# A change to a kernel

A Trainium2 kernel in Tile for eight cores. Each change is traced through the code before it is run; then its result is given, and at the end why.

## The inputs

From the reference program:

~~~python
D_MODEL = 1024
BATCH = 1
SEQ = 1024
DEPTH = 1
MEM_TOKENS = 256
N_MEM_HEADS = 4
DH_MEM = 128
MEM_WIDTH = N_MEM_HEADS * DH_MEM
N_DIFF_HEADS = 8
DH_DIFF = 64
DIFF_Q_WIDTH = N_DIFF_HEADS * 2 * DH_DIFF
DIFF_V_WIDTH = N_DIFF_HEADS * 2 * DH_DIFF
Q_BLOCK = 128
POOL_WINDOWS = (2, 4, 8, 16)
POOL_GROUPS = len(POOL_WINDOWS)
POOL_GROUP_WIDTH = 128
POOL_WIDTH = POOL_GROUPS * POOL_GROUP_WIDTH
N_BRANCHES = 3
IN_COLS = 2 * DIFF_Q_WIDTH + DIFF_V_WIDTH + POOL_WIDTH + MEM_WIDTH + N_BRANCHES * D_MODEL
D_FF = 2816
CONV_WIDTH = 3
NORM_EPS = 1e-6
kernel_name = "hybrid_diffattn_pool_memxattn_convffn"
_drawn_inputs = setup_float32
def setup_float32(seed: int = 0) -> dict:
    key = jax.random.key(0)
    ks = jax.random.split(key, 24)
    def nrm(k, shape, scale):
        return jax.random.normal(k, shape, jnp.float32) * scale
    def gain(k, n):
        return 1.0 + nrm(k, (DEPTH, n), 0.05)
    return {
        "x": nrm(ks[0], (BATCH, SEQ, D_MODEL), 1.0),
        "mem": nrm(ks[1], (BATCH, MEM_TOKENS, D_MODEL), 1.0),
        "norm_mix_pre": gain(ks[2], D_MODEL),
        "w_in": nrm(ks[3], (DEPTH, D_MODEL, IN_COLS), D_MODEL ** -0.5),
        "lambda_q1": nrm(ks[4], (DEPTH, DH_DIFF), 0.1),
        "lambda_k1": nrm(ks[5], (DEPTH, DH_DIFF), 0.1),
        "lambda_q2": nrm(ks[6], (DEPTH, DH_DIFF), 0.1),
        "lambda_k2": nrm(ks[7], (DEPTH, DH_DIFF), 0.1),
        "subln_g": gain(ks[8], 2 * DH_DIFF),
        "w_attn_branch": nrm(ks[9], (DEPTH, DIFF_V_WIDTH, D_MODEL), DIFF_V_WIDTH ** -0.5),
        "pool_w": nrm(ks[10], (DEPTH, POOL_GROUPS, POOL_GROUP_WIDTH, POOL_GROUP_WIDTH), POOL_GROUP_WIDTH ** -0.5),
        "pool_scale": gain(ks[11], POOL_WIDTH),
        "w_pool_branch": nrm(ks[12], (DEPTH, POOL_WIDTH, D_MODEL), POOL_WIDTH ** -0.5),
        "norm_mem": gain(ks[13], D_MODEL),
        "w_mem_kv": nrm(ks[14], (DEPTH, D_MODEL, 2 * MEM_WIDTH), D_MODEL ** -0.5),
        "w_mem_branch": nrm(ks[15], (DEPTH, MEM_WIDTH, D_MODEL), MEM_WIDTH ** -0.5),
        "w_out": nrm(ks[16], (DEPTH, D_MODEL, D_MODEL), D_MODEL ** -0.5),
        "norm_mix_post": gain(ks[17], D_MODEL),
        "norm_ffn_pre": gain(ks[18], D_MODEL),
        "w_up": nrm(ks[19], (DEPTH, D_MODEL, 2 * D_FF), D_MODEL ** -0.5),
        "conv_w": nrm(ks[20], (DEPTH, CONV_WIDTH, 2 * D_FF), CONV_WIDTH ** -0.5),
        "conv_b": nrm(ks[21], (DEPTH, 2 * D_FF), 0.02),
        "w_down": nrm(ks[22], (DEPTH, D_FF, D_MODEL), D_FF ** -0.5),
        "norm_ffn_post": gain(ks[23], D_MODEL),
    }
def setup_float32(seed=0):
    import zlib
    import numpy as np
    out = dict(_drawn_inputs(seed))
    spreads = {}
    factors = {'lambda_k1': 17.188,
     'lambda_q2': 20.771,
     'norm_mem': 8.0,
     'conv_b': 3.316,
     'subln_g': 8.0,
     'pool_scale': 8.0}
    for name, (base, spread) in spreads.items():
        noise = np.random.default_rng([zlib.crc32(name.encode()), seed]).standard_normal(out[name].shape)
        drawn = base * np.exp(spread * noise) if base else spread * noise
        out[name] = __import__('jax').numpy.asarray(drawn.astype(out[name].dtype))
    for name, factor in factors.items():
        out[name] = (out[name] * factor).astype(out[name].dtype)
    return out
def setup_inputs():
    return {k: jnp.asarray(v).astype(jnp.bfloat16) for k, v in setup_float32(0).items()}
~~~

## The kernel

This version passes the check below. Parts that the changes do not touch are left out, as marked.

~~~python
from concourse import bass, mybir
from concourse.masks import make_identity
BF = mybir.dt.bfloat16
F32 = mybir.dt.float32
ALU = mybir.AluOpType
ACTF = mybir.ActivationFunctionType
AX = mybir.AxisListType
S, D, EPS = 1024, 1024, 1e-6
KB = D // 128
PAD = 18
WIN = 146
HW = 130
SLOT = 196
DFF = 2816
NEG = -1.0e30
def input_shard_spec():
    return {}
def kernel(tc, ins, outs):
    nc = tc.nc
    pid = nc.partition_id()
    groups = [list(range(8))]
    DEP = mybir.DependencyInfo(mybir.DependencyClass.Sync, mybir.DependencyReason.DATA)
    ORD = mybir.DependencyInfo(mybir.DependencyClass.NoSync, mybir.DependencyReason.DATA)
    def after(b, a, info=DEP):
        tc.add_manual_dep(b.ins, a.ins.name, info, reason="kernel order")
# ... lines 26 to 34 left out
    V, A, G, T, SY = nc.vector, nc.scalar, nc.gpsimd, nc.tensor, nc.sync
    from contextlib import ExitStack
    with ExitStack() as st:
        cst = st.enter_context(tc.tile_pool(name="cst", bufs=1))
        wts = st.enter_context(tc.tile_pool(name="wts", bufs=9))
        sm = st.enter_context(tc.tile_pool(name="sm", bufs=4))
        psg = st.enter_context(tc.tile_pool(name="psg", bufs=2, space=bass.MemoryType.PSUM))
        psf = st.enter_context(tc.tile_pool(name="psf", bufs=1, space=bass.MemoryType.PSUM))
        psh = st.enter_context(tc.tile_pool(name="psh", bufs=1, space=bass.MemoryType.PSUM))
        p1 = ExitStack()
        ph1 = p1.enter_context(tc.tile_pool(name="ph1", bufs=1))
        pe = ExitStack()
        xst = pe.enter_context(tc.tile_pool(name="xst", bufs=1))
        wmk = ph1.tile([128, 2, KB, 128], BF, name="wmk")
        wmq = ph1.tile([128, KB, 128], BF, name="wmq")
        hGm = ph1.tile([128, 8, KB, 32], BF, name="hGm")
        memT = ph1.tile([128, KB, 256], BF, name="memT")
        qT = ph1.tile([128, S], BF, name="qT")
        kT = ph1.tile([128, S], BF, name="kT")
        v = ph1.tile([128, 8, 128], BF, name="v")
        bias = ph1.tile([128, 1024], F32, name="bias")
        ob = ph1.tile([128, 8, 128], BF, name="ob")
        kTm = ph1.tile([128, 256], BF, name="kTm")
        vm = ph1.tile([128, 2, 128], BF, name="vm")
        qTm = ph1.tile([128, 512], BF, name="qTm")
        Pm = ph1.tile([128, 4, 256], BF, name="Pm")
        PTm = ph1.tile([128, 2, 512], BF, name="PTm")
        wu_p = ph1.tile([128, KB, 512], BF, name="wu_p")
        hw = ph1.tile([128, KB, WIN], BF, name="hw")
        u = ph1.tile([128, 4, WIN], F32, name="u")
        cnt = ph1.tile([128, 32], F32, name="cnt")
        cnt0 = ph1.tile([128, 32], F32, name="cnt0")
        ic = ph1.tile([128, 4, HW], F32, name="ic")
        ic0 = ph1.tile([128, 4, 32], F32, name="ic0")
        pp = ph1.tile([128, 4, HW], BF, name="pp")
        wsum = [ph1.tile([128, 4, WIN], F32, name=f"ws{g}") for g in range(2)]
        ptm = ph1.tile([128, HW], F32, name="ptm")
        snd = ph1.tile([128, 8, SLOT], BF, name="snd")
        wg = ph1.tile([128, KB, 384], BF, name="wg")
        hG = [ph1.tile([128, 8, 4, 128], BF, name=f"hG{p}") for p in range(2)]
        snd2 = ph1.tile([128, 8, 3, HW], BF, name="snd2")
        mh = pid // 2
        half = pid % 2
        xo = cst.tile([128, D], BF, name="xo")
        SY.dma_start(out=xo[:], in_=x[bass.ds(pid * 128, 128), :])
        xm = cst.tile([64, D], BF, name="xm")
        gcA = cst.tile([16, 128], BF, name="gcA")
        V.memset(xm[:], 0.0)
        A.dma_start(out=gcA[0:8, :], in_=ins["norm_mix_pre"][0, :].rearrange("(b p) -> b p", p=128))
        A.dma_start(out=gcA[8:16, :], in_=ins["norm_mem"][0, :].rearrange("(b p) -> b p", p=128))
        SY.dma_start(out=xm[0:PAD, :], in_=x[bass.ds((pid * 128 + 1024 - PAD) % 1024, PAD), :])
        SY.dma_start(out=xm[32:64, :], in_=ins["mem"][0, bass.ds(pid * 32, 32), :])
        ident = cst.tile([128, 128], BF, name="ident")
        make_identity(nc, ident[:])
        mhalf = cst.tile([128, 1], F32, name="mhalf")
        G.memset(mhalf[:], -0.5)
        i8 = cst.tile([128, 8], F32, name="i8")
        G.iota(i8[:], pattern=[[1, 8]], base=0, channel_multiplier=0, allow_small_or_imprecise_dtypes=True)
        epst = cst.tile([128, 1], F32, name="epst")
        V.memset(epst[:], EPS)
        warm = sm.tile([128, 1], F32, name="warm")
        A.activation(warm[:], epst[:], ACTF.Exp)
        wqkv = xst.tile([128, 3, KB, 128], BF, name="wqkv")
        for j in range(3):
            SY.dma_start(out=wqkv[:, j], in_=w_in[:, :, bass.ds(pid * 128 + j * 1024, 128)])
        def rstd_col(ss, scale, name, eps=EPS):
            if eps is not None:
                a = sm.tile([128, 1], F32, name=name + "_a", tag="rs_a")
                G.tensor_scalar(a[:], ss, scale, eps, op0=ALU.mult, op1=ALU.add)
                ss = a[:]
            b = sm.tile([128, 1], F32, name=name + "_b", tag="rs_b")
            G.tensor_tensor(b[:], ss, mhalf[:], op=ALU.pow)
            return b
        hmask = cst.tile([128, 1], F32, name="hmask")
        V.tensor_scalar(hmask[:], i8[:, bass.ds(pid, 1)], 1.0, None, op0=ALU.min)
        gcp = cst.tile([128, 16], F32, name="gcp")
        tp = psh.tile([128, 1024], BF, name="tpva", tag="h")
        T.transpose(tp[:, 0:16], gcA[:], ident[0:16, 0:16])
        A.copy(gcp[:], tp[:, 0:16])
        jk = xn = xst.tile([128, D], BF, name="xn")
        ssa = sm.tile([128, 2], F32, name="ssa")
# ... lines 116 to 118 left out
        var = sm.tile([128, 1], F32, name="var")
        V.scalar_tensor_tensor(var[:], ssa[:, 0:1], 1.0 / D, ssa[:, 1:2], op0=ALU.mult, op1=ALU.add)
        rso = sm.tile([128, 1], F32, name="rso")
        G.tensor_tensor(rso[:], var[:], mhalf[:], op=ALU.pow)
        V.tensor_scalar(xn[:], xo[:], rso[:], None, op0=ALU.mult)
        tpx = psg.tile([128, KB, 128], BF, name="tpx", tag="g")
        for k in range(KB):
            T.transpose(tpx[:, k], xn[:, k * 128:(k + 1) * 128], ident[:])
        gx = gcp[:, 0:8].unsqueeze(2)
        gm = gcp[:, 8:16].unsqueeze(2)
        hs = [xst.tile([128, 4, 128], BF, name=f"hs{p}") for p in range(2)]
        hm_s = xst.tile([128, KB, 32], BF, name="hm_s")
        V.tensor_tensor(hs[0][:], tpx[:, 0:4], gx[:, 0:4].broadcast_to([128, 4, 128]), op=ALU.mult)
        for k in range(4, 8):
            last = A.activation(hs[1][:, k - 4], tpx[:, k], ACTF.Copy, scale=gcp[:, k:k + 1])
        ssm = sm.tile([64, 1], F32, name="ssm")
        jm = xmn = xst.tile([64, D], BF, name="xmn")
        z = V.tensor_tensor_reduce(jm[:], xm[:], xm[:], 1.0 / D, EPS, op0=ALU.mult, op1=ALU.add, accum_out=ssm[:])
        after(z, last)
        rsm = sm.tile([64, 1], F32, name="rsm")
        G.tensor_tensor(rsm[:], ssm[:], mhalf[0:64, :], op=ALU.pow)
        V.tensor_scalar(rsm[0:32, :], rsm[0:32, :], hmask[0:32, :], None, op0=ALU.mult)
        V.tensor_scalar(xmn[:], xm[:], rsm[:], None, op0=ALU.mult)
        tpm = psg.tile([128, KB, 64], BF, name="tpm", tag="g")
        for k in range(KB):
            T.transpose(tpm[:, k], xmn[:, k * 128:(k + 1) * 128], ident[0:64, 0:64])
        V.tensor_tensor(hm_s[:], tpm[:, :, 32:64], gm.broadcast_to([128, KB, 32]), op=ALU.mult)
        with tc.collective(replica_groups=groups, shared_outs=[hG[0][:], hG[1][:], hGm[:]], sems=3) as cc:
            for p, (dst, src) in enumerate(((hG[0], hs[0]), (hG[1], hs[1]), (hGm, hm_s))):
                cc.remote_dma_broadcast_einops(dst[:].rearrange("p r k t -> p r (k t)"), src[:].rearrange("p k t -> p (k t)"),
                                               remote_sem=cc.sems[p], repeat="R p f -> S p R f")
            for p, dst in enumerate((hG[0], hG[1], hGm)):
                cc.wait_inc(cc.sems[p], 16, acquire=[dst[:]])
            trig = cc.triggers[1]
        V.tensor_tensor(hw[:, :, 0:PAD], tpm[:, :, 0:PAD], gx.broadcast_to([128, KB, PAD]), op=ALU.mult)
        for p in range(2):
            V.tensor_copy(hw[:, 4 * p:4 * p + 4, PAD:WIN], hs[p][:])
        bulk = []
        def load(out, in_, first=None, cuts=1):
            n = out.shape[1]
            for c in range(cuts):
                a, b = n * c // cuts, n * (c + 1) // cuts
                d = SY.dma_start(out=out[:, a:b], in_=in_[:, a:b])
                if first is not None and c == 0:
                    after(d, first)
                if len(bulk) >= 4:
                    after(d, bulk[-4])
                bulk.append(d)
# ... lines 167 to 170 left out
        lamv = cst.tile([128, 4, 64], BF, name="lamv")
        for j, nm in enumerate(("lambda_q1", "lambda_k1", "lambda_q2", "lambda_k2")):
            after(SY.dma_start(out=lamv[:, j], in_=ins[nm][0:1, :].broadcast_to([128, 64])), trig)
        gcol = cst.tile([128, 128], BF, name="gcol")
        z = G.memset(gcol[:], 0.0)
        after(z, last)
        rows = {}
        r = 0
        for nm, src, n in (
            ("subln", ins["subln_g"][0, :], 1),
            ("mix_post", ins["norm_mix_post"][0, :], 8),
            ("ffn_pre", ins["norm_ffn_pre"][0, :], 8),
            ("pool_scale", ins["pool_scale"][0, :], 4),
            ("conv_b", ins["conv_b"][0, :], 44),
# ... lines 185 to 189 left out
        pw = cst.tile([128, 4, 128], BF, name="pw")
        load(pw[:], ins["pool_w"][0, :, :, :].rearrange("g c d -> c g d"))
        cwr = cst.tile([44, 3, 128], BF, name="cwr")
        after(SY.dma_start(out=cwr[:], in_=ins["conv_w"][0, :, :].rearrange("j (b p) -> b j p", p=128)), trig)
        rcv = cst.tile([128, 8, SLOT], BF, name="rcv")
        rcv2 = cst.tile([128, 24, HW], BF, name="rcv2")
        rcv2v = rcv2[:].rearrange("p (r j) f -> p r j f", r=8)
        slt = cst.tile([128, 8], F32, name="slt")
# ... lines 198 to 200 left out
        sl = cst.tile([128, 1], F32, name="sl")
# ... lines 202 to 210 left out
        ones = cst.tile([128, 128], BF, name="ones")
# ... lines 212 to 214 left out
        ps_s = pss.enter_context(tc.tile_pool(name="pss", bufs=2, space=bass.MemoryType.PSUM))
        pqk = [ps_s.tile([128, 1024], F32, name=f"pqk{j}", tag="S") for j in range(2)]
        for p in range(2):
            for j in range(2):
                for kk in range(4):
                    for hh in range(2):
                        T.matmul(pqk[j][:, hh * 512:(hh + 1) * 512].rearrange("p (r t) -> p r t", r=4),
                                 lhsT=wqkv[:, j, 4 * p + kk, :], rhs=hG[p][:, 4 * hh:4 * hh + 4, kk],
                                 start=(p == 0 and kk == 0), stop=(p == 1 and kk == 3))
        A.activation(qT[:], pqk[0][:], ACTF.Copy, scale=0.125)
        V.tensor_copy(kT[:], pqk[1][:])
        for grp in (1, 0):
            ps = psg.tile([128, 4, 128], F32, name=f"psv{grp}", tag="g")
            for i in range(4):
                for k in range(KB):
                    T.matmul(ps[:, i, :], lhsT=hG[k // 4][:, grp * 4 + i, k % 4], rhs=wqkv[:, 2, k, :],
                             start=(k == 0), stop=(k == KB - 1))
            if grp:
                A.copy(v[:, grp * 4:(grp + 1) * 4, :], ps[:])
            else:
                vev = V.tensor_copy(v[:, grp * 4:(grp + 1) * 4, :], ps[:])
        lj = xst.tile([128, 64], F32, name="lj")
        ls = cst.tile([128, 2], F32, name="ls")
# ... lines 238 to 240 left out
        le = cst.tile([128, 2], F32, name="le")
        A.activation(le[:], ls[:], ACTF.Exp)
        nlam = cst.tile([128, 1], F32, name="nlam")
        V.scalar_tensor_tensor(nlam[:], le[:, 1:2], -0.2, le[:, 0:1], op0=ALU.add, op1=ALU.subtract)
        gc = cst.tile([128, 128], F32, name="gc")
        tp = psh.tile([128, 1024], BF, name="tpv", tag="h")
        z = T.transpose(tp[:, 0:128], gcol[:], ident[:])
        after(z, vev)
        V.tensor_copy(gc[:], tp[:, 0:128])
        def col(nm, b):
            return gc[:, rows[nm] + b:rows[nm] + b + 1]
        def cols(nm, b0, b1, w):
            return gc[:, rows[nm] + b0:rows[nm] + b1].unsqueeze(2).broadcast_to([128, b1 - b0, w])
        sub8 = cst.tile([128, 1], F32, name="sub8")
# ... lines 255 to 257 left out
        att = pss.enter_context(tc.tile_pool(name="att", bufs=2, reuse_waits="tile"))
        oss = sm.tile([128, 8], F32, name="oss")
        Pt, Lt = {}, {}
        def scores(i):
            W = 128 * (i + 1)
            l = sm.tile([128, 2], F32, name=f"l{i}", tag="l")
            Ps, Ss = [], []
            for c in range(2):
                Ss.append(ps_s.tile([128, 1024], F32, name=f"S{i}{c}", tag="S"))
            for a in range(0, W, 512):
                b = min(W, a + 512)
                for c in range(2):
                    T.matmul(Ss[c][:, a:b], lhsT=qT[c * 64:(c + 1) * 64, i * 128:(i + 1) * 128],
                             rhs=kT[c * 64:(c + 1) * 64, a:b], start=True, stop=True)
            for c in range(2):
                t = att.tile([128, 1024], F32, name=f"t{i}{c}", tag="t")
                nm = sm.tile([128, 1], F32, name=f"nm{i}{c}", tag="nm")
                V.tensor_tensor_reduce(t[:, 0:W], Ss[c][:, 0:W], bias[:, 896 - 128 * i:1024], -1.0, 3.0e38,
                                       op0=ALU.add, op1=ALU.min, accum_out=nm[:])
                P = att.tile([128, 1024], BF, name=f"P{i}{c}", tag=f"P{c}")
                A.activation(P[:, 0:W], t[:, 0:W], ACTF.Exp, bias=nm[:], scale=-1.0, accum_out=l[:, c:c + 1])
                Ps.append(P)
            Pt[i], Lt[i] = Ps, l
        def values(i):
            Ps, l = Pt[i], Lt[i]
            rc = sm.tile([128, 2], F32, name=f"rc{i}", tag="rc")
            V.reciprocal(rc[:], l[:])
            dg = att.tile([128, 2, 128], BF, name=f"dg{i}", tag="dg")
            V.tensor_scalar(dg[:, 0], ident[:], rc[:, 0:1], None, op0=ALU.mult)
            V.tensor_scalar(dg[:, 1], ident[:], rc[:, 1:2], nlam[:], op0=ALU.mult, op1=ALU.mult)
            AT = att.tile([128, 8, 128], BF, name=f"AT{i}", tag="AT")
            for q0 in range(0, i + 1, 4):
                q1 = min(i + 1, q0 + 4)
                ps = psg.tile([128, 4, 128], F32, name=f"psat{i}{q0}", tag="g")
                for kb in range(q0, q1):
                    T.matmul(ps[:, kb - q0], lhsT=Ps[0][:, kb * 128:(kb + 1) * 128], rhs=dg[:, 0], start=True, stop=False)
                    T.matmul(ps[:, kb - q0], lhsT=Ps[1][:, kb * 128:(kb + 1) * 128], rhs=dg[:, 1], start=False, stop=True)
                if i % 2 == 0 or q0:
                    A.copy(AT[:, q0:q1], ps[:, 0:q1 - q0])
                else:
                    V.tensor_copy(AT[:, q0:q1], ps[:, 0:q1 - q0])
            o = psg.tile([128, 512], F32, name=f"o{i}", tag="g")
            for kb in range(i + 1):
                T.matmul(o[:, 0:128], lhsT=AT[:, kb], rhs=v[:, kb], start=(kb == 0), stop=(kb == i))
            A.copy(ob[:, i], o[:, 0:128])
            jk = sm.tile([128, 128], BF, name=f"ajk{i}", tag="ajk", bufs=2)
            V.tensor_tensor_reduce(jk[:], ob[:, i], ob[:, i], 1.0 / 128, EPS, op0=ALU.mult, op1=ALU.add, accum_out=oss[:, i:i + 1])
        def finish(a, b):
            n = b - a
            rs = sm.tile([128, 8], F32, name=f"ors{a}")
            G.tensor_tensor(rs[:, a:b], oss[:, a:b], mhalf[:].broadcast_to([128, n]), op=ALU.pow)
            V.tensor_tensor(ob[:, a:b], ob[:, a:b], rs[:, a:b].unsqueeze(2).broadcast_to([128, n, 128]), op=ALU.mult)
            tp = psh.tile([128, 8, 128], BF, name=f"tpa{a}", tag="h")
            for i in range(a, b):
                T.transpose(tp[:, i - a], ob[:, i], ident[:])
            A.activation(snd[:, a:b, 2:HW], tp[:, 0:n], ACTF.Copy, scale=sub8[:])
            c = min(b, 7)
            V.tensor_copy(snd[:, a + 1:c + 1, 0:2], snd[:, a:c, 128:130])
        def gate(j):
            for hh in range(2):
                ps = psf.tile([128, 4, 128], F32, name=f"psg{j}{hh}", tag="f")
                for k in range(KB):
                    T.matmul(ps[:], lhsT=wg[:, k, j * 128:(j + 1) * 128], rhs=hG[k // 4][:, 4 * hh:4 * hh + 4, k % 4],
                             start=(k == 0), stop=(k == KB - 1))
                tanh = A.activation(snd2[:, 4 * hh:4 * hh + 4, j, 2:HW], ps[:], ACTF.Tanh, scale=0.5)
            V.tensor_copy(snd2[:, 1:8, j, 0:2], snd2[:, 0:7, j, 128:130])
            return tanh
# ... lines 325 to 331 left out
        ps = psh.tile([128, 2, 256], F32, name="pskm", tag="h")
# ... lines 333 to 340 left out
        ps = psh.tile([128, 512], F32, name="psqm", tag="h")
        for k in range(KB):
            T.matmul(ps[:].rearrange("p (r j) -> p r j", r=8), lhsT=wmq[:, k, :], rhs=hG[k // 4][:, :, k % 4, bass.ds(half * 64, 64)], start=(k == 0), stop=(k == KB - 1))
        A.activation(qTm[:], ps[:], ACTF.Copy, scale=128.0 ** -0.5)
        scores(3)
        values(4)
        nmm = sm.tile([128, 4], F32, name="nmm")
        lm = sm.tile([128, 4], F32, name="lm")
        for tpr in range(2):
            ps = psh.tile([128, 2, 256], F32, name=f"pssm{tpr}", tag="h")
# ... lines 351 to 357 left out
        rlm = sm.tile([128, 4], F32, name="rlm")
# ... lines 359 to 366 left out
        tp = psh.tile([128, 2, 512], BF, name="tppm", tag="h")
# ... lines 368 to 371 left out
        ps = psh.tile([128, 512], F32, name="psom", tag="h")
# ... lines 373 to 381 left out
        with tc.collective(replica_groups=groups, shared_outs=[rcv[:]], sems=1) as cc:
            cc.remote_dma_broadcast_einops(rcv[:], snd[:], remote_sem=cc.sems[0], rearrange="R p S f -> S p R f")
            cc.wait_inc(cc.sems[0], 16, acquire=[rcv[:]])
        gate(0)
        gate(1)
        pid128 = sm.tile([128, 1], F32, name="pid128")
# ... lines 388 to 396 left out
        for gp in range(2):
            ps = psf.tile([128, 2, 256], F32, name=f"psu{gp}", tag="f")
# ... lines 399 to 413 left out
        yp = cst.tile([128, 4, HW], BF, name="yp")
        for g in range(4):
            ps = psh.tile([128, 512], F32, name=f"psyp{g}", tag="h")
# ... lines 417 to 419 left out
        with tc.collective(replica_groups=groups, shared_outs=[rcv2[:]], sems=1) as cc:
            cc.remote_dma_broadcast_einops(rcv2[:].rearrange("p (r j) f -> p r (j f)", r=8), snd2[:].rearrange("p s j f -> p s (j f)"),
                                           remote_sem=cc.sems[0], rearrange="R p S f -> S p R f")
            cc.wait_inc(cc.sems[0], 16, acquire=[rcv2[:]])
        pss.close()
        p1.close()
        psi = st.enter_context(tc.tile_pool(name="psi", bufs=4, space=bass.MemoryType.PSUM))
        pha = st.enter_context(tc.tile_pool(name="pha", bufs=1, reuse_waits="tile"))
        wtb = st.enter_context(tc.tile_pool(name="wtb", bufs=7, reuse_waits="tile"))
        ph2 = st.enter_context(tc.tile_pool(name="ph2", bufs=1, reuse_waits="tile"))
        def wtile(name, shape, early):
            return (wts if early else wtb).tile(shape, BF, name=name, tag="w")
# ... lines 432 to 439 left out
        gpost = ph2.tile([128, D], BF, name="gpost")
# ... lines 441 to 443 left out
        wup = []
# ... lines 445 to 449 left out
        SY.dma_start(out=gpost[:], in_=ins["norm_ffn_post"][0:1, :].broadcast_to([128, D]))
# ... lines 451 to 456 left out
        cw = cst.tile([128, 3, 44], F32, name="cw")
        tp2 = psg.tile([128, 3, 64], BF, name="tpc", tag="g")
# ... lines 459 to 461 left out
        xT = pha.tile([128, KB, HW], F32, name="xT", tag="xT")
        tp = psg.tile([128, KB, 128], BF, name="tpxo", tag="g")
# ... lines 464 to 466 left out
        tph = psg.tile([128, KB, 32], BF, name="tpxh", tag="g")
        for k in range(KB):
            T.transpose(tph[:, k], xm[0:32, k * 128:(k + 1) * 128], ident[0:32, 0:32])
        V.tensor_scalar(xT[:, :, 0:2], tph[:, :, 16:18], hmask[:], None, op0=ALU.mult)
        xTb = pha.tile([128, KB, HW], BF, name="xTb")
        G.tensor_copy(xTb[:], xT[:])
        sx = pha.tile([128, KB, HW], BF, name="sx")
        G.tensor_tensor(sx[:], xT[:], xT[:], op=ALU.mult)
        xg = pha.tile([128, KB, HW], BF, name="xg")
        G.tensor_tensor(xg[:], xT[:], cols("ffn_pre", 0, KB, HW), op=ALU.mult)
        gh = cst.tile([128, KB], F32, name="gh")
        G.tensor_scalar(gh[:], gc[:, rows["mix_post"]:rows["mix_post"] + 8], 0.5, None, op0=ALU.mult)
        gf = cst.tile([128, KB], F32, name="gf")
        G.tensor_tensor(gf[:], gh[:], gc[:, rows["ffn_pre"]:rows["ffn_pre"] + 8], op=ALU.mult)
        twos = cst.tile([128, 128], BF, name="twos")
        G.memset(twos[:], 2.0)
        om = pha.tile([128, 4, HW], BF, name="om")
# ... lines 484 to 487 left out
        mix = ph2.tile([128, KB, HW], BF, name="mix")
        tgv = rcv2[:].rearrange("p (b d) f -> p d b f", b=3)
        for d in range(KB):
            ps = psi.tile([128, 3, HW], F32, name=f"psb{d}", tag="i")
# ... lines 492 to 498 left out
            m3 = ph2.tile([128, 3, HW], BF, name=f"m3{d}", tag="m3", bufs=3)
            V.scalar_tensor_tensor(m3[:], tgv[:, d], 1.0, ps[:], op0=ALU.add, op1=ALU.mult)
            ma = ph2.tile([128, HW], BF, name=f"ma{d}", tag="ma", bufs=3)
            V.tensor_tensor(ma[:], m3[:, 0], m3[:, 1], op=ALU.add)
            V.tensor_tensor(mix[:, d], ma[:], m3[:, 2], op=ALU.add)
        yg = ph2.tile([128, KB, HW], BF, name="yg")
        sy = ph2.tile([128, KB, HW], BF, name="sy", tag="sy")
        sxy = ph2.tile([128, KB, HW], BF, name="sxy", tag="sxy")
        syy = ph2.tile([128, KB, HW], BF, name="syy", tag="sq")
        s_y = psg.tile([128, HW], F32, name="s_y", tag="g")
        s_x = psg.tile([128, HW], F32, name="s_x", tag="g")
        for k in range(KB):
            T.matmul(s_x[:], lhsT=ones[:], rhs=sx[:, k], start=(k == 0), stop=(k == KB - 1))
        mx = ph2.tile([128, HW], F32, name="mx")
# ... lines 513 to 515 left out
        s_xy = psh.tile([128, HW], F32, name="s_xy", tag="h")
        s_yy = psf.tile([128, HW], F32, name="s_yy", tag="f")
        yf = ph2.tile([128, KB, HW], BF, name="yf")
        for d0, d1 in ((0, 3), (3, 6), (6, 7), (7, 8)):
            ps = psi.tile([128, 3, HW], F32, name=f"pso{d0}", tag="i")
            for d in range(d0, d1):
                for k in range(KB):
                    T.matmul(ps[:, d - d0], lhsT=wo[d // 4][:, k, (d % 4) * 128:(d % 4 + 1) * 128], rhs=mix[:, k],
                             start=(k == 0), stop=(k == KB - 1))
            z = A.activation(sy[:, d0:d1], ps[:, 0:d1 - d0], ACTF.Square, scale=0.5)
            after(z, table, ORD)
            V.tensor_tensor(yg[:, d0:d1], ps[:, 0:d1 - d0], gh[:, d0:d1].unsqueeze(2).broadcast_to([128, d1 - d0, HW]), op=ALU.mult)
            V.tensor_tensor(sxy[:, d0:d1], yg[:, d0:d1], xTb[:, d0:d1], op=ALU.mult)
            V.tensor_tensor(syy[:, d0:d1], yg[:, d0:d1], yg[:, d0:d1], op=ALU.mult)
            for d in range(d0, d1):
                A.activation(yf[:, d], ps[:, d - d0], ACTF.Copy, scale=gf[:, d:d + 1])
            for dst, sq, w in ((s_y, sy, ones), (s_xy, sxy, twos), (s_yy, syy, ones)):
                for d in range(d0, d1):
                    T.matmul(dst[:], lhsT=w[:], rhs=sq[:, d], start=(d == 0), stop=(d == 7))
        def rsqrt_mean(s, nm):
            lv = ph2.tile([128, HW], F32, name=nm + "l")
            a = A.activation(lv[:], s, ACTF.Ln, scale=1.0 / D, bias=epst[:])
            after(a, table, ORD)
            r = ph2.tile([128, HW], F32, name=nm)
            A.activation(r[:], lv[:], ACTF.Exp, scale=-0.5)
            return r, lv
        r1, l1 = rsqrt_mean(s_y[:], "r1")
        r1h = ph2.tile([128, HW], BF, name="r1h")
        A.activation(r1h[:], l1[:], ACTF.Exp, scale=-0.5)
        q1 = ph2.tile([128, HW], F32, name="q1")
# ... lines 546 to 548 left out
        q4i = V.tensor_tensor(q1[:], q1[:], mx[:], op=ALU.add)
        l2 = q1
        A.activation(l2[:], q1[:], ACTF.Ln, scale=1.0 / D, bias=epst[:])
        r2 = ph2.tile([128, HW], BF, name="r2")
# ... lines 553 to 555 left out
        h2 = ph2.tile([128, KB, HW], BF, name="h2")
        def bc(r, n):
            return r[:].unsqueeze(1).broadcast_to([128, n, HW])
        for e in range(2):
            E = G if e else V
            z = E.tensor_tensor(yf[:, 4 * e:4 * e + 4], yf[:, 4 * e:4 * e + 4], bc(r1h, 4), op=ALU.mult)
            if e == 0:
                after(z, q4i, ORD)
            pool_last = E.tensor_tensor(yf[:, 4 * e:4 * e + 4], yf[:, 4 * e:4 * e + 4], xg[:, 4 * e:4 * e + 4], op=ALU.add)
        for e in range(2):
            h2i = V.tensor_tensor(h2[:, 4 * e:4 * e + 4], yf[:, 4 * e:4 * e + 4], bc(r2, 4), op=ALU.mult)
        x1 = ph2.tile([128, KB, HW], F32, name="x1", tag="x1")
        z = G.tensor_tensor(x1[:], yg[:], bc(r1, KB), op=ALU.mult)
        after(z, pool_last, ORD)
        G.tensor_tensor(x1[:], x1[:], xT[:], op=ALU.add)
        act = ph2.tile([128, 22, 128], BF, name="act")
        def up_mm(blk, ps, k0, k1, js=(0, 1)):
            for j in js:
                for k in range(k0, k1):
                    mm = T.matmul(ps[:, j], lhsT=wup[blk // 2][:, k, j, (blk % 2) * 128:(blk % 2 + 1) * 128], rhs=h2[:, k],
                                  start=(k == 0), stop=(k == KB - 1))
            return mm
        for c in range(11):
            for tt in range(2):
                blk = c * 2 + tt
                if blk == 0 or blk > 3:
                    ps = psi.tile([128, 2, HW], F32, name=f"psf{blk}", tag="i")
                if blk == 0:
                    first = [ps] + [psi.tile([128, 2, HW], F32, name=f"psf{b}", tag="i") for b in range(1, 4)]
                    for k0 in (0, 4):
                        for b in range(4):
                            up_mm(b, first[b], k0, k0 + 4, (0,))
                    for b in range(4):
                        up_mm(b, first[b], 0, KB, (1,))
                elif blk < 4:
                    ps = first[blk]
                else:
                    mm = up_mm(blk, ps, 0, KB)
                    if blk == 8:
                        up8 = mm
                res = []
                for j in range(2):
                    bi = j * 22 + blk
                    t0 = ph2.tile([128, 128], F32, name=f"c0{blk}{j}", tag=f"c0{j}", bufs=3)
                    z = A.activation(t0[:], ps[:, j, 0:128], ACTF.Identity, scale=cw[:, 0, bi:bi + 1], bias=col("conv_b", bi))
                    after(z, table2, ORD)
                    t1 = ph2.tile([128, 128], F32, name=f"c1{blk}{j}", tag=f"c1{j}", bufs=3)
                    V.scalar_tensor_tensor(t1[:], ps[:, j, 1:129], cw[:, 1, bi:bi + 1], t0[:], op0=ALU.mult, op1=ALU.add)
                    t2 = ph2.tile([128, 128], BF, name=f"c2{blk}{j}", tag=f"c2{j}", bufs=4)
                    V.scalar_tensor_tensor(t2[:], ps[:, j, 2:130], cw[:, 2, bi:bi + 1], t1[:], op0=ALU.mult, op1=ALU.add)
                    res.append(t2)
                ge = ph2.tile([128, 128], BF, name=f"ge{blk}", tag="ge", bufs=3)
                A.activation(ge[:], res[0][:], ACTF.Gelu_apprx_tanh)
                G.tensor_tensor(act[:, blk], ge[:], res[1][:], op=ALU.mult)
        x1b = ph2.tile([128, KB, HW], BF, name="x1b", tag="sy")
        G.tensor_copy(x1b[:, :, 0:128], x1[:, :, 2:HW])
        tp = psg.tile([128, KB, 128], BF, name="tpr", tag="g")
        for k in range(KB):
            after(T.transpose(tp[:, k], x1b[:, k, 0:128], ident[:]), up8, ORD)
        x1t = ph2.tile([128, D], BF, name="x1t")
        A.copy(x1t[:], tp[:].rearrange("p k t -> p (k t)"))
        mine = ph2.tile([128, KB * HW], BF, name="mine", tag="sxy")
        ff = pha.tile([128, KB * HW], F32, name="ff", tag="xT")
        ss2 = sm.tile([128, 2], F32, name="ss2")
        pd = [psg.tile([128, 512], F32, name=f"psd{j}", tag="g") for j in range(2)]
# ... lines 621 to 623 left out
        for j in range(2):
            jk = ph2.tile([128, 512], BF, name=f"fjk{j}", tag="fjk", bufs=1)
            A.activation(jk[:], pd[j][:], ACTF.Square, accum_out=ss2[:, j:j + 1])
            V.tensor_tensor(ff[:, j * 512:(j + 1) * 512], pd[j][:], gpost[:, j * 512:(j + 1) * 512], op=ALU.mult)
        sst = sm.tile([128, 1], F32, name="sst")
        G.tensor_tensor(sst[:], ss2[:, 0:1], ss2[:, 1:2], op=ALU.add)
        rf = rstd_col(sst[:], 1.0 / D, "f")
        for j in range(2):
            V.scalar_tensor_tensor(mine[:, j * 512:(j + 1) * 512], ff[:, j * 512:(j + 1) * 512], rf[:],
                                   x1t[:, j * 512:(j + 1) * 512], op0=ALU.mult, op1=ALU.add)
        every = [wtb.tile([128, 8, 512], BF, name=f"every{j}", tag="w") for j in range(2)]
        with tc.collective(replica_groups=groups, shared_outs=[e[:] for e in every], sems=2) as cc:
            for j in range(2):
                cc.remote_dma_broadcast_einops(every[j][:], mine[:, j * 512:(j + 1) * 512], remote_sem=cc.sems[j], repeat="R p f -> S p R f")
            for j in range(2):
                cc.wait_inc(cc.sems[j], 16, acquire=[every[j][:]])
        ov = outs[0][0, :, :].rearrange("(r p) f -> p r f", p=128)
        for j in range(2):
            SY.dma_start(out=ov[:, :, j * 512:(j + 1) * 512], in_=every[j][:])
~~~

## The check

Each version is built for the chip and then run in the instruction-level simulator with its race detector on. The run must end, and the outputs must be finite and agree with the reference within bounds. A version can fail by a data race, a semaphore race, a deadlock, NaN or inf, wrong values, a read of memory that it has not written, or a refusal by the build. The simulator fills memory that was never written with NaN and refuses most reads of bytes that still belong to an earlier tile. Tile gives a tile its slot at its first write; tiles of one tag take their slots in the order in which the code first writes them, while other ready work may be reordered; a deadlock over slots is found when the kernel is built. The race detector takes semaphore waits and drains, with what follows from them, as order. Queue order serves between TensorE's matmuls and transposes, except in the row-tile case below; on another engine it does not order a compute instruction's write after an earlier compute instruction's read, whatever the distance. It also counts as data races, when nothing orders them, two engines on one PSUM bank and 32-partition quadrant, reads included; two matmuls from different row tiles of one tiling mode into one bank and quadrant; and two Pool instructions in which different Q7 cores both read or both write the same 16 partitions, the cores being counted from each operand's start partition. A wait on an engine's compute instruction covers its earlier compute instructions. Most reads of SBUF or PSUM bytes last written under another tensor's name are refused, padding included.

## Change 1, to the kernel above

~~~diff
--- before.py
+++ after.py
@@ -1,4 +1,7 @@
 from concourse import bass, mybir
+from concourse.kernels.custom_comms.operand import DstId, remote_transfer
+from concourse.libnrt import (TRN2_NUM_CORES_PER_NODE, PhysicalAddress, get_dma_mask_from_physical,
+                              logical_to_physical_core_id)
 from concourse.masks import make_identity
 BF = mybir.dt.bfloat16
 F32 = mybir.dt.float32
@@ -71,7 +74,7 @@
         ptm = ph1.tile([128, HW], F32, name="ptm")
         snd = ph1.tile([128, 8, SLOT], BF, name="snd")
         wg = ph1.tile([128, KB, 384], BF, name="wg")
-        hG = [ph1.tile([128, 8, 4, 128], BF, name=f"hG{p}") for p in range(2)]
+        hG = [ph1.tile([128, 8, 2, 128], BF, name=f"hG{p}") for p in range(4)]
         snd2 = ph1.tile([128, 8, 3, HW], BF, name="snd2")
         mh = pid // 2
         half = pid % 2
@@ -120,17 +123,19 @@
         V.scalar_tensor_tensor(var[:], ssa[:, 0:1], 1.0 / D, ssa[:, 1:2], op0=ALU.mult, op1=ALU.add)
         rso = sm.tile([128, 1], F32, name="rso")
         G.tensor_tensor(rso[:], var[:], mhalf[:], op=ALU.pow)
-        V.tensor_scalar(xn[:], xo[:], rso[:], None, op0=ALU.mult)
-        tpx = psg.tile([128, KB, 128], BF, name="tpx", tag="g")
-        for k in range(KB):
-            T.transpose(tpx[:, k], xn[:, k * 128:(k + 1) * 128], ident[:])
+        dro = xst.tile([128, 128], BF, name="dro")
+        V.tensor_scalar(dro[:], ident[:], rso[:], None, op0=ALU.mult)
+        tpx = [psg.tile([128, 4, 128], F32, name=f"tpx{p}", tag="g") for p in range(2)]
+        for k in range(KB):
+            T.matmul(tpx[k // 4][:, k % 4], lhsT=xo[:, k * 128:(k + 1) * 128], rhs=dro[:], start=True, stop=True)
         gx = gcp[:, 0:8].unsqueeze(2)
         gm = gcp[:, 8:16].unsqueeze(2)
-        hs = [xst.tile([128, 4, 128], BF, name=f"hs{p}") for p in range(2)]
+        hs = [xst.tile([128, 2, 128], BF, name=f"hs{p}") for p in range(4)]
         hm_s = xst.tile([128, KB, 32], BF, name="hm_s")
-        V.tensor_tensor(hs[0][:], tpx[:, 0:4], gx[:, 0:4].broadcast_to([128, 4, 128]), op=ALU.mult)
-        for k in range(4, 8):
-            last = A.activation(hs[1][:, k - 4], tpx[:, k], ACTF.Copy, scale=gcp[:, k:k + 1])
+        for p in (0, 2):
+            V.tensor_tensor(hs[p][:], tpx[p // 2][:, 0:2], gx[:, 2 * p:2 * p + 2].broadcast_to([128, 2, 128]), op=ALU.mult)
+            for k in (2, 3):
+                last = A.activation(hs[p + 1][:, k - 2], tpx[p // 2][:, k], ACTF.Copy, scale=gcp[:, 2 * p + k:2 * p + k + 1])
         ssm = sm.tile([64, 1], F32, name="ssm")
         jm = xmn = xst.tile([64, D], BF, name="xmn")
         z = V.tensor_tensor_reduce(jm[:], xm[:], xm[:], 1.0 / D, EPS, op0=ALU.mult, op1=ALU.add, accum_out=ssm[:])
@@ -139,20 +144,21 @@
         G.tensor_tensor(rsm[:], ssm[:], mhalf[0:64, :], op=ALU.pow)
         V.tensor_scalar(rsm[0:32, :], rsm[0:32, :], hmask[0:32, :], None, op0=ALU.mult)
         V.tensor_scalar(xmn[:], xm[:], rsm[:], None, op0=ALU.mult)
-        tpm = psg.tile([128, KB, 64], BF, name="tpm", tag="g")
+        tpm = psh.tile([128, KB, 64], BF, name="tpm", tag="h")
         for k in range(KB):
             T.transpose(tpm[:, k], xmn[:, k * 128:(k + 1) * 128], ident[0:64, 0:64])
         V.tensor_tensor(hm_s[:], tpm[:, :, 32:64], gm.broadcast_to([128, KB, 32]), op=ALU.mult)
-        with tc.collective(replica_groups=groups, shared_outs=[hG[0][:], hG[1][:], hGm[:]], sems=3) as cc:
-            for p, (dst, src) in enumerate(((hG[0], hs[0]), (hG[1], hs[1]), (hGm, hm_s))):
+        with tc.collective(replica_groups=groups, shared_outs=[t[:] for t in hG] + [hGm[:]], sems=5) as cc:
+            pairs = list(zip(hG + [hGm], hs + [hm_s]))
+            for p, (dst, src) in enumerate(pairs):
                 cc.remote_dma_broadcast_einops(dst[:].rearrange("p r k t -> p r (k t)"), src[:].rearrange("p k t -> p (k t)"),
                                                remote_sem=cc.sems[p], repeat="R p f -> S p R f")
-            for p, dst in enumerate((hG[0], hG[1], hGm)):
+            for p, (dst, src) in enumerate(pairs):
                 cc.wait_inc(cc.sems[p], 16, acquire=[dst[:]])
-            trig = cc.triggers[1]
+            trig = cc.triggers[3]
         V.tensor_tensor(hw[:, :, 0:PAD], tpm[:, :, 0:PAD], gx.broadcast_to([128, KB, PAD]), op=ALU.mult)
-        for p in range(2):
-            V.tensor_copy(hw[:, 4 * p:4 * p + 4, PAD:WIN], hs[p][:])
+        for p in range(4):
+            V.tensor_copy(hw[:, 2 * p:2 * p + 2, PAD:WIN], hs[p][:])
         bulk = []
         def load(out, in_, first=None, cuts=1):
             n = out.shape[1]
@@ -214,20 +220,20 @@
         pss = ExitStack()
         ps_s = pss.enter_context(tc.tile_pool(name="pss", bufs=2, space=bass.MemoryType.PSUM))
         pqk = [ps_s.tile([128, 1024], F32, name=f"pqk{j}", tag="S") for j in range(2)]
-        for p in range(2):
+        for p in range(4):
             for j in range(2):
-                for kk in range(4):
+                for kk in range(2):
                     for hh in range(2):
                         T.matmul(pqk[j][:, hh * 512:(hh + 1) * 512].rearrange("p (r t) -> p r t", r=4),
-                                 lhsT=wqkv[:, j, 4 * p + kk, :], rhs=hG[p][:, 4 * hh:4 * hh + 4, kk],
-                                 start=(p == 0 and kk == 0), stop=(p == 1 and kk == 3))
+                                 lhsT=wqkv[:, j, 2 * p + kk, :], rhs=hG[p][:, 4 * hh:4 * hh + 4, kk],
+                                 start=(p == 0 and kk == 0), stop=(p == 3 and kk == 1))
         A.activation(qT[:], pqk[0][:], ACTF.Copy, scale=0.125)
         V.tensor_copy(kT[:], pqk[1][:])
         for grp in (1, 0):
             ps = psg.tile([128, 4, 128], F32, name=f"psv{grp}", tag="g")
             for i in range(4):
                 for k in range(KB):
-                    T.matmul(ps[:, i, :], lhsT=hG[k // 4][:, grp * 4 + i, k % 4], rhs=wqkv[:, 2, k, :],
+                    T.matmul(ps[:, i, :], lhsT=hG[k // 2][:, grp * 4 + i, k % 2], rhs=wqkv[:, 2, k, :],
                              start=(k == 0), stop=(k == KB - 1))
             if grp:
                 A.copy(v[:, grp * 4:(grp + 1) * 4, :], ps[:])
@@ -317,7 +323,7 @@
             for hh in range(2):
                 ps = psf.tile([128, 4, 128], F32, name=f"psg{j}{hh}", tag="f")
                 for k in range(KB):
-                    T.matmul(ps[:], lhsT=wg[:, k, j * 128:(j + 1) * 128], rhs=hG[k // 4][:, 4 * hh:4 * hh + 4, k % 4],
+                    T.matmul(ps[:], lhsT=wg[:, k, j * 128:(j + 1) * 128], rhs=hG[k // 2][:, 4 * hh:4 * hh + 4, k % 2],
                              start=(k == 0), stop=(k == KB - 1))
                 tanh = A.activation(snd2[:, 4 * hh:4 * hh + 4, j, 2:HW], ps[:], ACTF.Tanh, scale=0.5)
             V.tensor_copy(snd2[:, 1:8, j, 0:2], snd2[:, 0:7, j, 128:130])
@@ -340,7 +346,7 @@
         V.tensor_copy(vm[:], ps[:, 1].rearrange("p (m d) -> p m d", m=2))
         ps = psh.tile([128, 512], F32, name="psqm", tag="h")
         for k in range(KB):
-            T.matmul(ps[:].rearrange("p (r j) -> p r j", r=8), lhsT=wmq[:, k, :], rhs=hG[k // 4][:, :, k % 4, bass.ds(half * 64, 64)], start=(k == 0), stop=(k == KB - 1))
+            T.matmul(ps[:].rearrange("p (r j) -> p r j", r=8), lhsT=wmq[:, k, :], rhs=hG[k // 2][:, :, k % 2, bass.ds(half * 64, 64)], start=(k == 0), stop=(k == KB - 1))
         A.activation(qTm[:], ps[:], ACTF.Copy, scale=128.0 ** -0.5)
         scores(3)
         values(4)
@@ -469,15 +475,14 @@
             T.transpose(tph[:, k], xm[0:32, k * 128:(k + 1) * 128], ident[0:32, 0:32])
         V.tensor_scalar(xT[:, :, 0:2], tph[:, :, 16:18], hmask[:], None, op0=ALU.mult)
         xTb = pha.tile([128, KB, HW], BF, name="xTb")
-        G.tensor_copy(xTb[:], xT[:])
+        A.copy(xTb[:], xT[:])
         sx = pha.tile([128, KB, HW], BF, name="sx")
-        G.tensor_tensor(sx[:], xT[:], xT[:], op=ALU.mult)
+        A.activation(sx[:], xT[:], ACTF.Square)
         xg = pha.tile([128, KB, HW], BF, name="xg")
         G.tensor_tensor(xg[:], xT[:], cols("ffn_pre", 0, KB, HW), op=ALU.mult)
-        gh = cst.tile([128, KB], F32, name="gh")
-        G.tensor_scalar(gh[:], gc[:, rows["mix_post"]:rows["mix_post"] + 8], 0.5, None, op0=ALU.mult)
+        gp = gc[:, rows["mix_post"]:rows["mix_post"] + 8]
         gf = cst.tile([128, KB], F32, name="gf")
-        G.tensor_tensor(gf[:], gh[:], gc[:, rows["ffn_pre"]:rows["ffn_pre"] + 8], op=ALU.mult)
+        G.tensor_tensor(gf[:], gp, gc[:, rows["ffn_pre"]:rows["ffn_pre"] + 8], op=ALU.mult)
         twos = cst.tile([128, 128], BF, name="twos")
         G.memset(twos[:], 2.0)
         om = pha.tile([128, 4, HW], BF, name="om")
@@ -499,8 +504,9 @@
             m3 = ph2.tile([128, 3, HW], BF, name=f"m3{d}", tag="m3", bufs=3)
             V.scalar_tensor_tensor(m3[:], tgv[:, d], 1.0, ps[:], op0=ALU.add, op1=ALU.mult)
             ma = ph2.tile([128, HW], BF, name=f"ma{d}", tag="ma", bufs=3)
-            V.tensor_tensor(ma[:], m3[:, 0], m3[:, 1], op=ALU.add)
-            V.tensor_tensor(mix[:, d], ma[:], m3[:, 2], op=ALU.add)
+            E = V if d == 7 else G
+            E.tensor_tensor(ma[:], m3[:, 0], m3[:, 1], op=ALU.add)
+            E.tensor_tensor(mix[:, d], ma[:], m3[:, 2], op=ALU.add)
         yg = ph2.tile([128, KB, HW], BF, name="yg")
         sy = ph2.tile([128, KB, HW], BF, name="sy", tag="sy")
         sxy = ph2.tile([128, KB, HW], BF, name="sxy", tag="sxy")
@@ -515,20 +521,23 @@
         after(table, z, ORD)
         s_xy = psh.tile([128, HW], F32, name="s_xy", tag="h")
         s_yy = psf.tile([128, HW], F32, name="s_yy", tag="f")
-        yf = ph2.tile([128, KB, HW], BF, name="yf")
+        yf = [ph2.tile([128, 4, HW], BF, name=f"yf{e}") for e in range(2)]
         for d0, d1 in ((0, 3), (3, 6), (6, 7), (7, 8)):
             ps = psi.tile([128, 3, HW], F32, name=f"pso{d0}", tag="i")
             for d in range(d0, d1):
                 for k in range(KB):
                     T.matmul(ps[:, d - d0], lhsT=wo[d // 4][:, k, (d % 4) * 128:(d % 4 + 1) * 128], rhs=mix[:, k],
                              start=(k == 0), stop=(k == KB - 1))
-            z = A.activation(sy[:, d0:d1], ps[:, 0:d1 - d0], ACTF.Square, scale=0.5)
+            yb = ph2.tile([128, 3, HW], BF, name=f"yb{d0}", tag="yb", bufs=3)
+            n = d1 - d0
+            z = A.activation(yb[:, 0:n], ps[:, 0:n], ACTF.Copy, scale=0.5)
             after(z, table, ORD)
-            V.tensor_tensor(yg[:, d0:d1], ps[:, 0:d1 - d0], gh[:, d0:d1].unsqueeze(2).broadcast_to([128, d1 - d0, HW]), op=ALU.mult)
+            A.activation(sy[:, d0:d1], yb[:, 0:n], ACTF.Square)
+            V.tensor_tensor(yg[:, d0:d1], yb[:, 0:n], gp[:, d0:d1].unsqueeze(2).broadcast_to([128, n, HW]), op=ALU.mult)
             V.tensor_tensor(sxy[:, d0:d1], yg[:, d0:d1], xTb[:, d0:d1], op=ALU.mult)
             V.tensor_tensor(syy[:, d0:d1], yg[:, d0:d1], yg[:, d0:d1], op=ALU.mult)
             for d in range(d0, d1):
-                A.activation(yf[:, d], ps[:, d - d0], ACTF.Copy, scale=gf[:, d:d + 1])
+                A.activation(yf[d // 4][:, d % 4], yb[:, d - d0], ACTF.Copy, scale=gf[:, d:d + 1])
             for dst, sq, w in ((s_y, sy, ones), (s_xy, sxy, twos), (s_yy, syy, ones)):
                 for d in range(d0, d1):
                     T.matmul(dst[:], lhsT=w[:], rhs=sq[:, d], start=(d == 0), stop=(d == 7))
@@ -557,52 +566,45 @@
         def bc(r, n):
             return r[:].unsqueeze(1).broadcast_to([128, n, HW])
         for e in range(2):
-            E = G if e else V
-            z = E.tensor_tensor(yf[:, 4 * e:4 * e + 4], yf[:, 4 * e:4 * e + 4], bc(r1h, 4), op=ALU.mult)
-            if e == 0:
-                after(z, q4i, ORD)
-            pool_last = E.tensor_tensor(yf[:, 4 * e:4 * e + 4], yf[:, 4 * e:4 * e + 4], xg[:, 4 * e:4 * e + 4], op=ALU.add)
-        for e in range(2):
-            h2i = V.tensor_tensor(h2[:, 4 * e:4 * e + 4], yf[:, 4 * e:4 * e + 4], bc(r2, 4), op=ALU.mult)
+            z = V.tensor_tensor(yf[e][:], yf[e][:], bc(r1h, 4), op=ALU.mult)
+            after(z, q4i if e == 0 else h2i, ORD)
+            V.tensor_tensor(yf[e][:], yf[e][:], xg[:, 4 * e:4 * e + 4], op=ALU.add)
+            h2i = V.tensor_tensor(h2[:, 4 * e:4 * e + 4], yf[e][:], bc(r2, 4), op=ALU.mult)
         x1 = ph2.tile([128, KB, HW], F32, name="x1", tag="x1")
         z = G.tensor_tensor(x1[:], yg[:], bc(r1, KB), op=ALU.mult)
-        after(z, pool_last, ORD)
         G.tensor_tensor(x1[:], x1[:], xT[:], op=ALU.add)
         act = ph2.tile([128, 22, 128], BF, name="act")
-        def up_mm(blk, ps, k0, k1, js=(0, 1)):
-            for j in js:
-                for k in range(k0, k1):
-                    mm = T.matmul(ps[:, j], lhsT=wup[blk // 2][:, k, j, (blk % 2) * 128:(blk % 2 + 1) * 128], rhs=h2[:, k],
-                                  start=(k == 0), stop=(k == KB - 1))
+        def up_mm(blk, ps, j, k0, k1):
+            for k in range(k0, k1):
+                mm = T.matmul(ps, lhsT=wup[blk // 2][:, k, j, (blk % 2) * 128:(blk % 2 + 1) * 128], rhs=h2[:, k],
+                              start=(k == 0), stop=(k == KB - 1))
             return mm
+        early = [psi.tile([128, 2, HW], F32, name=f"psf_{b}", tag="i") for b in range(4)]
+        for k0 in (0, 4):
+            for b in range(4):
+                up_mm(b // 2, early[b][:, 0], b % 2, k0, k0 + 4)
         for c in range(11):
             for tt in range(2):
                 blk = c * 2 + tt
-                if blk == 0 or blk > 3:
+                if blk < 2:
+                    pj = [early[blk * 2 + j][:, 0] for j in range(2)]
+                else:
                     ps = psi.tile([128, 2, HW], F32, name=f"psf{blk}", tag="i")
-                if blk == 0:
-                    first = [ps] + [psi.tile([128, 2, HW], F32, name=f"psf{b}", tag="i") for b in range(1, 4)]
-                    for k0 in (0, 4):
-                        for b in range(4):
-                            up_mm(b, first[b], k0, k0 + 4, (0,))
-                    for b in range(4):
-                        up_mm(b, first[b], 0, KB, (1,))
-                elif blk < 4:
-                    ps = first[blk]
-                else:
-                    mm = up_mm(blk, ps, 0, KB)
+                    pj = [ps[:, j] for j in range(2)]
+                    for j in range(2):
+                        mm = up_mm(blk, pj[j], j, 0, KB)
                     if blk == 8:
                         up8 = mm
                 res = []
                 for j in range(2):
                     bi = j * 22 + blk
                     t0 = ph2.tile([128, 128], F32, name=f"c0{blk}{j}", tag=f"c0{j}", bufs=3)
-                    z = A.activation(t0[:], ps[:, j, 0:128], ACTF.Identity, scale=cw[:, 0, bi:bi + 1], bias=col("conv_b", bi))
+                    z = A.activation(t0[:], pj[j][:, 0:128], ACTF.Identity, scale=cw[:, 0, bi:bi + 1], bias=col("conv_b", bi))
                     after(z, table2, ORD)
                     t1 = ph2.tile([128, 128], F32, name=f"c1{blk}{j}", tag=f"c1{j}", bufs=3)
-                    V.scalar_tensor_tensor(t1[:], ps[:, j, 1:129], cw[:, 1, bi:bi + 1], t0[:], op0=ALU.mult, op1=ALU.add)
+                    V.scalar_tensor_tensor(t1[:], pj[j][:, 1:129], cw[:, 1, bi:bi + 1], t0[:], op0=ALU.mult, op1=ALU.add)
                     t2 = ph2.tile([128, 128], BF, name=f"c2{blk}{j}", tag=f"c2{j}", bufs=4)
-                    V.scalar_tensor_tensor(t2[:], ps[:, j, 2:130], cw[:, 2, bi:bi + 1], t1[:], op0=ALU.mult, op1=ALU.add)
+                    V.scalar_tensor_tensor(t2[:], pj[j][:, 2:130], cw[:, 2, bi:bi + 1], t1[:], op0=ALU.mult, op1=ALU.add)
                     res.append(t2)
                 ge = ph2.tile([128, 128], BF, name=f"ge{blk}", tag="ge", bufs=3)
                 A.activation(ge[:], res[0][:], ACTF.Gelu_apprx_tanh)
@@ -622,21 +624,31 @@
             for j in range(2):
                 T.matmul(pd[j][:], lhsT=act[:, k], rhs=wdn[k // 4][:, k % 4, j * 512:(j + 1) * 512], start=(k == 0), stop=(k == 21))
         for j in range(2):
+            V.tensor_tensor(ff[:, j * 512:(j + 1) * 512], pd[j][:], gpost[:, j * 512:(j + 1) * 512], op=ALU.mult)
             jk = ph2.tile([128, 512], BF, name=f"fjk{j}", tag="fjk", bufs=1)
-            A.activation(jk[:], pd[j][:], ACTF.Square, accum_out=ss2[:, j:j + 1])
-            V.tensor_tensor(ff[:, j * 512:(j + 1) * 512], pd[j][:], gpost[:, j * 512:(j + 1) * 512], op=ALU.mult)
+            A.activation(jk[:], pd[1 - j][:], ACTF.Square, scale=1.0 / 32, accum_out=ss2[:, j:j + 1])
         sst = sm.tile([128, 1], F32, name="sst")
-        G.tensor_tensor(sst[:], ss2[:, 0:1], ss2[:, 1:2], op=ALU.add)
-        rf = rstd_col(sst[:], 1.0 / D, "f")
+        V.scalar_tensor_tensor(sst[:], ss2[:, 0:1], EPS, ss2[:, 1:2], op0=ALU.add, op1=ALU.add)
+        rf = rstd_col(sst[:], None, "f", eps=None)
+        every = [wtb.tile([128, 8, 512], BF, name=f"every{j}", tag="w") for j in range(2)]
         for j in range(2):
             V.scalar_tensor_tensor(mine[:, j * 512:(j + 1) * 512], ff[:, j * 512:(j + 1) * 512], rf[:],
                                    x1t[:, j * 512:(j + 1) * 512], op0=ALU.mult, op1=ALU.add)
-        every = [wtb.tile([128, 8, 512], BF, name=f"every{j}", tag="w") for j in range(2)]
         with tc.collective(replica_groups=groups, shared_outs=[e[:] for e in every], sems=2) as cc:
-            for j in range(2):
-                cc.remote_dma_broadcast_einops(every[j][:], mine[:, j * 512:(j + 1) * 512], remote_sem=cc.sems[j], repeat="R p f -> S p R f")
-            for j in range(2):
-                cc.wait_inc(cc.sems[j], 16, acquire=[every[j][:]])
+            for arm in tc.SwitchCoreId([mybir.EngineType.Pool], n=2 * TRN2_NUM_CORES_PER_NODE):
+                me = arm.logical % 8
+                here = logical_to_physical_core_id(arm.logical, arm.node_id_4 & 1, trn_type="TRN2")
+                to = logical_to_physical_core_id(arm.logical - me, arm.node_id_4 & 1, trn_type="TRN2")
+                free = get_dma_mask_from_physical(here, to)
+                mask = sum(1 << e for e in [e for e in range(16) if free >> e & 1][:8])
+                pa = PhysicalAddress.from_phys(to)
+                for j in range(2):
+                    cc.remote_dma_fused([remote_transfer(
+                        dst_ids=[DstId(rid=pa.rid, pnc=pa.pnc)], dma_engine_mask=mask, remote_sem=cc.sems[j].sem,
+                        src=mine[:, j * 512:(j + 1) * 512], dst=every[j][:, me])])
+                if me == 0:
+                    for j in range(2):
+                        cc.wait_inc(cc.sems[j], 64, acquire=[every[j][:]])
         ov = outs[0][0, :, :].rearrange("(r p) f -> p r f", p=128)
         for j in range(2):
             SY.dma_start(out=ov[:, :, j * 512:(j + 1) * 512], in_=every[j][:])
~~~

### Trace

1. Hunks, in the diff's order.
 - Imports: `DstId`, `remote_transfer`, the core-id helpers.
 - `hG`: two [128,8,4,128] tiles become four [128,8,2,128].
 - `tpx`: transposes of `xn` become matmuls of `xo` against `dro` = ident·rso, into two F32 tiles of tag g; `hs` becomes four.
 - `tpm` moves from psg tag g to psh tag h.
 - First collective: 5 sems, 5 broadcasts, `triggers[3]`; the `hw` copies follow.
 - pqk, psv, gate and psqm are re-indexed.
 - `xTb` and `sx` move to ScalarE; `gh` goes and `gp` comes; `ma` and `mix` move to Pool for d<7.
 - `yf` is split and `yb` is new.
 - The h2 chain is all VectorE; `early` replaces `first`.
 - Tail: square and ff order, sst, and a last collective under `SwitchCoreId` that sends to one core.

2. `hG` bytes: before 2·8·4·128·2 = 16384 per partition, after 4·8·2·128·2 = 16384. `hs` is likewise 2048 in both. `dro` adds 256 bytes. Across `hG`, `hs` and `dro` there is no growth worth adding up.

3. `tpx[p]` is 4·128·4 = 2048 bytes, one bank, two tiles on tag g with bufs=2. For k=0 the write is `tpx[0][:,0]`, k=3 `tpx[0][:,3]`, k=7 `tpx[1][:,3]`. Does a later `start=True` in the bank damage an earlier column block? Each group is a single matmul, and the Trainium skill's PSUM page states that `first_mm` clears bits, not data. The value is sum over t of xo[t,f]·ident[t,t']·rso, which is the scaled transpose. bf16 operands and F32 output are legal.

4. VectorE reads `tpx[0][:,0:2]` and ScalarE reads `tpx[0][:,2]` and `[:,3]`, in one bank and all quadrants. Could that be a bank conflict? Both are accesses to one tile, and Tile's bank tracking serializes a same-bank pair of two engines within a tensor. For p=2, `gcp[:, 2*p+k]` is columns 6 and 7, and `gx[:,4:6]` goes to `hs[2]`; the columns match.

5. `tpm` is [128,8,64] BF = 1024 bytes in the single h slot. Its predecessor is `tpva`, last read by `A.copy(gcp...)`; its successor `tpv` is written after `hw[:, :, 0:PAD]` reads `tpm`. In code order the reads precede the successor's write, so no slot cycle appears.

6. First collective: pairs 0..4 are hG0..3 and hGm, sems 0..4, each waited at 16, as each broadcast was before. `triggers[3]` is the last hG trigger, as `triggers[1]` was. pqk: p=0,kk=0 is wqkv k-block 0; p=2,kk=1 is 5; p=3,kk=1 is 7 with stop. `hG[k // 2]`, `k % 2` agree in psv, gate and psqm.

7. Scale arithmetic: `gh` was 0.5·g. Now `yb` = 0.5·y, yg = yb·g, sy = yb², yf = yb·g·ffn, with gf = g·ffn. These equal the old values apart from bf16 rounding. `yb` has bufs=3; the fourth trip (d0=7) reuses trip 0's slot, whose readers are the Square, the yg op and the yf copies, all on earlier trips.

8. Pool `ma` and `mix`: operands are SBUF only, on 128 partitions from 0, so each Q7 core reads what it wrote itself. d=7 uses VectorE on a fresh slice `mix[:, 7]`. `ma` rotates over 3 slots under Tile's dependencies.

9. h2 chain: for e=0 `after(z, q4i)`; for e=1 `h2i` was set in trip 0. `yf[e]` is written by ScalarE before it. `pool_last` has no printed use left.

10. `early`: four psi banks. b=0 is blk 0 j 0, b=1 blk 0 j 1, b=2 blk 1 j 0, b=3 blk 1 j 1; the reader takes `early[blk*2+j]`. Groups open together (k 0..3, then 4..7) lie in different banks. blk 2 takes a slot once blk 0's conv has read it. Within `psf{blk}`, j=0 finishes before j=1's start. Banks: psg 2 + psf 1 + psh 1 + psi 4 = 8.

11. sst: Square with scale 1/32 gives the sum of y²/1024 per half; adding EPS and the other half gives the mean plus EPS. `rstd_col(..., eps=None)` goes straight to pow. `jk` uses `pd[1-j]` into `ss2[:, j]`, and the sum is symmetric.

12. Last collective, by core. `me = arm.logical % 8`, and `to` is built from `arm.logical - me`. Core 0 sends to core 0, `every[j][:,0]`; core 3 sends to core 0, `every[j][:,3]`; core 7 to core 0, `every[j][:,7]`. The mask keeps 8 engines. At one increment per engine, 8 senders × 8 = 64 on core 0's sem j, matching `wait_inc(cc.sems[j], 64, ...)`. The count resolves if `free` has at least 8 bits set; that helper is not printed.

13. On core 0 then all eight row blocks of `every[j]` land before the wait ends, and the output store follows. Cores 1..7 skip `if me == 0:` and have nothing to wait for, so no hang shows.

14. What is in `every` on cores 1..7? The removed code was a `remote_dma_broadcast_einops` with `repeat="R p f -> S p R f"`, which filled all eight blocks on every core, plus a wait on every core. The new code names only `to` as destination. No printed line writes `every[j]` on cores 1..7, not even their own block: core 3's block 3 goes to core 0.

15. Is the read confined to core 0? The last lines are unchanged: `SY.dma_start(out=ov[:, :, j * 512:(j + 1) * 512], in_=every[j][:])`. They stand outside the `for arm` loop and outside `if me == 0`, so all eight cores issue both. On core 3 the first reads 8·512·2 = 8192 bytes per partition of `every[0]`.

16. What do those bytes hold? `every` comes from `wtb` tag "w", bufs=7, shared through `wtile` with the late weights. The slot's previous writer is a weight tile under another name, or, if none used it, memory not written as `every`. Declaring the tile in `shared_outs` moves no bytes on cores 1..7. The check refuses most reads of bytes last written under another tensor's name, and here all 8192 qualify.

17. Could order save it? No. No schedule brings data for `every` to cores 1..7, so the outcome does not depend on timing. Whether only core 0's output is compared does not matter to the read itself.

18. Ranking: the front-end and middle changes close. The one certain fault is the ungated output store on cores 1..7 reading a slot that nobody fills there. Forecast: the simulator should refuse that read as memory still holding another tile's data. A residual doubt is whether the collective marks `every` as owned on cores that receive nothing.

Verdict before the run: it reads memory that it has not written, or goes out of bounds (chance of passing: 27 in 100).

### Result

The version read memory that it had not written, or went out of bounds.

~~~text
concourse.bass_interp.WorkerFailure: Worker process crashed during simulation: 2 (exit code 1)
Worker 2 raised RuntimeError: Attempt to read data for sbuf tensor every0_2306 (id: 404) accessed memory that's potentially conflicting with
- wup3_1070 (line 437, id: 183)
~~~

## Trying a fix

Steps 14 to 16 found this fault. Worker 2 is a core with `me` unequal to 0; its ungated output store reads every0_2306, while the slot still holds weight tile wup3_1070. The repair limits both stores to core 0, the only destination of the sends.

~~~diff
--- before.py
+++ after.py
@@ -651,4 +651,5 @@
                         cc.wait_inc(cc.sems[j], 64, acquire=[every[j][:]])
         ov = outs[0][0, :, :].rearrange("(r p) f -> p r f", p=128)
-        for j in range(2):
-            SY.dma_start(out=ov[:, :, j * 512:(j + 1) * 512], in_=every[j][:])
+        with tc.If(pid < 1):
+            for j in range(2):
+                SY.dma_start(out=ov[:, :, j * 512:(j + 1) * 512], in_=every[j][:])
~~~

Cores 1 to 7 no longer read `every`, and core 0 reads it after the join, where a dependent waits for the announced 64. The new risks are the conditional block itself, a count that the mask does not supply, and a check that expects an output from cores 1 to 7, which now store none. The sends to one core suggest that only core 0's output matters, so a pass is more likely than not. Chance of passing: 66 in 100.

The patched version passed the check.

The run confirms that the read is gone and that the count of 64 is met on core 0, though it was not run on a chip. The patch cures the fault and keeps the sends to one core. It gives up the store on cores 1 to 7 and any interleaving of the two stores with instructions outside the `tc.If` block. The run does not prove each hunk of the change alone.

## Why change 1 failed

The rule that decides is the check's own: most reads of bytes that still belong to an earlier tile are refused, this store's among them. A wait supplies no data. Here `cc.wait_inc` declares a count; a dependent after the join waits for the largest count over the arms, and the join pads the other arms up to it, so the store goes ahead on cores that receive nothing.

Before the change, `repeat="R p f -> S p R f"` filled `every[j]` on every core, and each core's store waited for 16.

On a chip (not run) by the code the store would copy stale weight bytes into `ov` on the other cores; whether anything uses those copies is not printed.

The trace in hindsight. The forecast was right. Steps 14 to 16 decided it: one destination, then a store outside `if me == 0:`. Step 13 says that cores 1..7 "have nothing to wait for"; in fact their store after the join waits for 64, and the join's padding meets that, so the conclusion of no hang survives.

Step 12's 8 × 8 = 64 rested on `free`, from a helper not printed; the patched version keeps 64 and passes, which supports it. Step 16 left the previous writer open, and the message names it. Step 18's doubt is settled: the collective does not make the slot readable as `every` on cores that receive nothing. The patched version stores nothing on cores 1..7 and passes, so the check does not need their output, the point that step 17 left aside.

To carry over. When a broadcast to every core becomes a send to one core, check each later reader of the receive buffer: it must be confined to that core, or read only bytes that something else has written into the buffer on its own core; a wait after the join, padded on the other arms, brings no data there.
